# A change to a kernel

A Trainium2 kernel in Tile. Each change is traced through the code before it is run; then its result is given, and at the end why.

## The inputs

From the reference program:

~~~python
D_MODEL = 1024
BATCH = 1
SEQ = 1024
DEPTH = 1
DEC_BATCH = 1
DEC_SEQ = 512
PAST_LEN = 128
HEAD_DIM = 128
N_Q_HEADS = 8
N_KV_HEADS = 2
GROUP = N_Q_HEADS // N_KV_HEADS
Q_WIDTH = N_Q_HEADS * HEAD_DIM
KV_WIDTH = N_KV_HEADS * HEAD_DIM
WINDOW = 128
BLOCK = 128
ROT_DIM = HEAD_DIM // 4
ROPE_THETA = 500000.0
NEG_BIG = -1e30
LRU_WIDTH = 1280
LRU_BLOCKS = 10
LRU_BLOCK_DIM = LRU_WIDTH // LRU_BLOCKS
CONV_WIDTH = 4
CONV_PAD_LEFT = 2
LRU_C = 8.0
N_DIRS = 2
D_FF = ((8 * D_MODEL // 3 + 255) // 256) * 256
EPS = 1e-6
IN_WIDTH = Q_WIDTH + 2 * KV_WIDTH + 2 * LRU_WIDTH + 2 * D_MODEL
kernel_name = "hybrid_swa_rglru_parallel_encoder"
_drawn_inputs = setup_inputs
def setup_inputs(seed: int = 0) -> dict:
    key = jax.random.key(seed)
    ks = jax.random.split(key, 24)
    f32 = jnp.float32
    def nrm(k, shape, fan_in):
        return jax.random.normal(k, shape, f32) * (fan_in ** -0.5)
    def gain(k):
        return 1.0 + 0.05 * jax.random.normal(k, (DEPTH, D_MODEL), f32)
    a0 = jax.random.uniform(ks[12], (DEPTH, N_DIRS, LRU_WIDTH), f32, 0.9, 0.999)
    sig = a0 ** (1.0 / LRU_C)
    lam = jnp.log(sig) - jnp.log1p(-sig)
    return {
        "x_prompt": jax.random.normal(ks[0], (BATCH, SEQ, D_MODEL), f32),
        "x_sample": jax.random.normal(ks[1], (DEC_BATCH, DEC_SEQ, D_MODEL), f32),
        "norm_mix_pre": gain(ks[2]),
        "w_in": nrm(ks[3], (DEPTH, D_MODEL, IN_WIDTH), D_MODEL),
        "attn_sink": 0.5 * jax.random.normal(ks[4], (DEPTH, N_Q_HEADS), f32),
        "conv_w": nrm(ks[5], (DEPTH, CONV_WIDTH, LRU_WIDTH), CONV_WIDTH),
        "conv_b": 0.02 * jax.random.normal(ks[6], (DEPTH, LRU_WIDTH), f32),
        "lru_w_a": nrm(ks[7], (DEPTH, N_DIRS, LRU_BLOCKS, LRU_BLOCK_DIM, LRU_BLOCK_DIM), LRU_BLOCK_DIM),
        "lru_b_a": 0.02 * jax.random.normal(ks[8], (DEPTH, N_DIRS, LRU_WIDTH), f32),
        "lru_w_i": nrm(ks[9], (DEPTH, N_DIRS, LRU_BLOCKS, LRU_BLOCK_DIM, LRU_BLOCK_DIM), LRU_BLOCK_DIM),
        "lru_b_i": 0.02 * jax.random.normal(ks[10], (DEPTH, N_DIRS, LRU_WIDTH), f32),
        "lru_lambda": lam,
        "w_attn_proj": nrm(ks[13], (DEPTH, Q_WIDTH, D_MODEL), Q_WIDTH),
        "w_rec_proj": nrm(ks[14], (DEPTH, LRU_WIDTH, D_MODEL), LRU_WIDTH),
        "w_out": nrm(ks[15], (DEPTH, D_MODEL, D_MODEL), D_MODEL),
        "norm_mix_post": gain(ks[16]),
        "norm_ffn_pre": gain(ks[17]),
        "w_ffn_in": nrm(ks[18], (DEPTH, D_MODEL, 2 * D_FF), D_MODEL),
        "w_ffn_out": nrm(ks[19], (DEPTH, D_FF, D_MODEL), D_FF),
        "norm_ffn_post": gain(ks[20]),
    }
def setup_inputs(seed=0):
    import zlib
    import numpy as np
    out = dict(_drawn_inputs(seed))
    spreads = {}
    factors = {'attn_sink': 8.0, 'lru_b_a': 8.0, 'lru_b_i': 8.0}
    for name, (base, spread) in spreads.items():
        noise = np.random.default_rng([zlib.crc32(name.encode()), seed]).standard_normal(out[name].shape)
        drawn = base * np.exp(spread * noise) if base else spread * noise
        out[name] = __import__('jax').numpy.asarray(drawn.astype(out[name].dtype))
    for name, factor in factors.items():
        out[name] = (out[name] * factor).astype(out[name].dtype)
    return out
~~~

## The kernel

This version passes the check below.

~~~python
from contextlib import ExitStack
import numpy as np
import concourse.bass as bass
import concourse.tile as tile
from concourse import mybir
from concourse._compat import with_exitstack
F32 = mybir.dt.float32
F32R = mybir.dt.float32r
I32 = mybir.dt.int32
AF = mybir.ActivationFunctionType
ALU = mybir.AluOpType
PSUM = bass.MemoryType.PSUM
DRAM = bass.MemoryType.DRAM
D = 1024
KD = 8
T = 1536
CH = 512
SEQS = ((0, 1024), (1024, 512))
NB = 12
HD = 128
NQ = 8
NKV = 2
GRP = 4
NL = 10
FF = 2816
KF = 22
EPS = 1e-6
SCALE = 1.0 / float(np.sqrt(128.0))
NEG = -1e30
BLK_SEQ = [(0, 8)] * 8 + [(8, 12)] * 4
O_CONVW, O_CONVB, O_BA, O_BI, O_LAM = 0, 40, 50, 70, 90
O_NPRE, O_NPOST, O_NFFN, O_NFPOST, O_SINK = 110, 118, 126, 134, 142
NPAR = 150
LN2_HI = 0.693145751953125
LN2_LO = 1.42860682030941723212e-06
LOG2E = 1.4426950408889634
@with_exitstack
def layer(ctx, tc, xT, par, w_z, w_v, w_g, w_pa, w_pr, w_o, w_fi, w_fo, rope, cst, yT):
    nc = tc.nc
    pe, act, dve, pool, sp = nc.tensor, nc.scalar, nc.vector, nc.gpsimd, nc.sync
    ctx.enter_context(tc.manual_schedule())
    def f32(ap):
        return ap.bitcast(F32)
    dram = ctx.enter_context(tc.tile_pool(name="dram", bufs=1, space=DRAM))
    qsp = [dram.tile([128, T], F32, name=f"qsp{h}", tag=f"qsp{h}") for h in range(NQ)]
    ksp = [dram.tile([128, T], F32, name=f"ksp{h}", tag=f"ksp{h}") for h in range(NKV)]
    vsp = dram.tile([128, NB, 256], F32, name="vsp", tag="vsp")
    rsp = [dram.tile([128, T], F32, name=f"rsp{h}", tag=f"rsp{h}") for h in range(NL)]
    gsp = [dram.tile([128, T], F32, name=f"gsp{h}", tag=f"gsp{h}") for h in range(16)]
    asp = [dram.tile([128, T], F32, name=f"asp{h}", tag=f"asp{h}") for h in range(NQ)]
    const = ctx.enter_context(tc.tile_pool(name="const", bufs=1))
    P_ = const.tile([128, NPAR], F32, name="par")
    sp.dma_start(P_, par)
    cs = const.tile([128, 512], F32, name="cst")
    ident = cs[:, 0:128]
    mask = cs[:, 128:512]
    ones = const.tile([128, 128], F32, name="ones")
    dve.memset(ones, 1.0)
    lru = const.tile([128, 4, 20], F32, name="lru")
    negc, halfc = lru[:, 0, :], lru[:, 1, :]
    eps_t = const.tile([128, 1], F32, name="eps_t")
    dve.memset(eps_t, EPS)
    def rstd_from2(ps, out, t1, t2):
        act.activation(out, ps, AF.Abs_reciprocal_sqrt, bias=eps_t, scale=1.0 / D)
        dve.tensor_scalar(out=t2, in0=ps, scalar1=-0.5 / D, scalar2=-0.5 * EPS, op0=ALU.mult, op1=ALU.add)
        dve.tensor_tensor(out=t1, in0=out, in1=out, op=ALU.mult)
        dve.tensor_tensor(out=t1, in0=t1, in1=t2, op=ALU.mult)
        dve.scalar_tensor_tensor(out=out, in0=t1, scalar=1.5, in1=out, op0=ALU.add, op1=ALU.mult)
    def rstd_from(ps, out, t1, n):
        rstd_from2(ps[:, :n], out[:, :n], t1[:, :n], t1[:, n:2 * n])
    def softplus_const(pl):
        def t(nm):
            return pl.tile([128, 20], F32, name=nm)
        ay, kf, f, e, w, w2, p, r = (t(x) for x in ("ay", "kf", "fr", "ee", "ww", "w2", "pp", "rr"))
        ki = pl.tile([128, 20], I32, name="ki")
        lam = P_[:, O_LAM:O_LAM + 20]
        dve.tensor_scalar(out=ay, in0=lam, scalar1=-1.0, scalar2=None, op0=ALU.mult)
        dve.tensor_tensor(out=ay, in0=ay, in1=lam, op=ALU.max)
        dve.tensor_scalar(out=ay, in0=ay, scalar1=87.0, scalar2=None, op0=ALU.min)
        dve.tensor_scalar(out=kf, in0=ay, scalar1=LOG2E, scalar2=None, op0=ALU.mult)
        dve.tensor_copy(ki, kf)
        dve.tensor_copy(kf, ki)
        dve.tensor_scalar(out=f, in0=kf, scalar1=LN2_HI, scalar2=None, op0=ALU.mult)
        dve.tensor_tensor(out=f, in0=f, in1=ay, op=ALU.subtract)
        dve.scalar_tensor_tensor(out=f, in0=kf, scalar=LN2_LO, in1=f, op0=ALU.mult, op1=ALU.add)
        fact = [1.0]
        for j in range(1, 12):
            fact.append(fact[-1] * j)
        dve.tensor_scalar(out=p, in0=f, scalar1=1.0 / fact[11], scalar2=1.0 / fact[10],
                          op0=ALU.mult, op1=ALU.add)
        for j in range(9, -1, -1):
            dve.tensor_tensor(out=p, in0=p, in1=f, op=ALU.mult)
            dve.tensor_scalar(out=p, in0=p, scalar1=1.0 / fact[j], scalar2=None, op0=ALU.add)
        dve.tensor_scalar(out=kf, in0=kf, scalar1=-8388608.0, scalar2=127.0 * 8388608.0,
                          op0=ALU.mult, op1=ALU.add)
        dve.tensor_copy(ki, kf)
        dve.tensor_tensor(out=e, in0=p, in1=ki.bitcast(F32), op=ALU.mult)
        dve.tensor_scalar(out=w, in0=e, scalar1=2.0, scalar2=None, op0=ALU.add)
        dve.reciprocal(w, w)
        dve.tensor_tensor(out=w, in0=w, in1=e, op=ALU.mult)
        dve.tensor_tensor(out=w2, in0=w, in1=w, op=ALU.mult)
        dve.tensor_scalar(out=p, in0=w2, scalar1=1.0 / 19.0, scalar2=1.0 / 17.0,
                          op0=ALU.mult, op1=ALU.add)
        for j in (15.0, 13.0, 11.0, 9.0, 7.0, 5.0, 3.0):
            dve.tensor_tensor(out=p, in0=p, in1=w2, op=ALU.mult)
            dve.tensor_scalar(out=p, in0=p, scalar1=1.0 / j, scalar2=None, op0=ALU.add)
        dve.tensor_tensor(out=p, in0=p, in1=w2, op=ALU.mult)
        dve.tensor_tensor(out=p, in0=p, in1=w, op=ALU.mult)
        dve.tensor_tensor(out=p, in0=p, in1=w, op=ALU.add)
        dve.tensor_scalar(out=r, in0=lam, scalar1=-1.0, scalar2=0.0, op0=ALU.mult, op1=ALU.max)
        dve.scalar_tensor_tensor(out=r, in0=p, scalar=2.0, in1=r, op0=ALU.mult, op1=ALU.add)
        dve.tensor_scalar(out=negc, in0=r, scalar1=-8.0, scalar2=None, op0=ALU.mult)
        dve.tensor_scalar(out=halfc, in0=r, scalar1=4.0, scalar2=None, op0=ALU.mult)
    wp = ctx.enter_context(tc.tile_pool(name="wp", bufs=1))
    sides = {}
    def wpair(nm):
        t = wp.tile([128, 2, 1024], F32R, name=nm, tag="w", bufs=3)
        return t[:, 0, :], t[:, 1, :]
    def split(x, hi, lo, eng):
        act.activation(hi, x, AF.Copy)
        eng.tensor_tensor(out=lo, in0=x, in1=f32(hi), op=ALU.subtract)
    class Stream:
        def __init__(self, specs):
            self.specs, self.raws, self.hls = specs, {}, {}
            self.nl = self.ns = self.i = 0
        def load_to(self, j):
            while self.nl < min(j, len(self.specs)):
                src = self.specs[self.nl][0]
                n = src.shape[1]
                r = wp.tile([128, 1024], F32, name=f"wr{self.nl}", tag="wraw", bufs=3)
                sp.dma_start(r[:, :n], src)
                self.raws[self.nl] = r[:, :n]
                self.nl += 1
        def split_to(self, j):
            while self.ns < min(j, len(self.specs)):
                self.load_to(self.ns + 1)
                _, alloc, eng = self.specs[self.ns]
                x = self.raws.pop(self.ns)
                n = x.shape[1]
                hi, lo = alloc(f"w{self.ns}")
                split(x, hi[:, :n], lo[:, :n], eng)
                self.hls[self.ns] = (hi, lo)
                self.ns += 1
        def next(self, ls=2):
            self.split_to(self.i + 1)
            w = self.hls.pop(self.i)
            self.i += 1
            self.ahead(ls)
            return w
        def ahead(self, ls=2):
            self.split_to(self.i + ls)
            self.load_to(self.ns + 3)
    def mm3(ps, ws, rhs, start=True, stop=True):
        for _ in mm3_steps(ps, ws, rhs, start, stop):
            pass
    def mm3_steps(ps, ws, rhs, start=True, stop=True):
        n = len(ws)
        for k, (wh, wl) in enumerate(ws):
            xh, xl = rhs[k]
            pe.matmul(ps, wh, xh, start=start and k == 0, stop=False)
            pe.matmul(ps, wh, xl, start=False, stop=False)
            pe.matmul(ps, wl, xh, start=False, stop=stop and k == n - 1)
            yield
    def wk(w, nk=8, m=128):
        return [(w[0][:, k * m:(k + 1) * m], w[1][:, k * m:(k + 1) * m]) for k in range(nk)]
    ZK, ZQ, ZRX, ZRG, ZGA = 0, 2, 10, 20, 30
    NHALF = 4
    cpools = {}
    def unit(nm, tag="u1"):
        return cpools[tag].tile([128, 2, CH], F32R, name=nm, tag=tag)
    def upair(nm):
        return [unit(f"{nm}{x}").rearrange("p a b -> p (a b)") for x in "hl"]
    def bpair(nm):
        t = b0.tile([128, 2, 1024], F32R, name=nm, tag="bw", bufs=1)
        return t[:, 0, :], t[:, 1, :]
    specs = [(w_v[j], wpair, pool) for j in range(2)] + [(w_z[ZK], wpair, pool), (w_z[ZK + 1], bpair, pool)]
    specs += [(w_z[ZQ + j], wpair, pool) for j in range(NQ)]
    for n in range(NL):
        specs += [(w_z[ZRX + n], wpair, pool), (w_z[ZRG + n], wpair, pool), (w_g[n], wpair, pool)]
    specs += [(w_z[ZGA + j], wpair, pool) for j in range(16)]
    for c in range(3):
        for m in range(0, KD, 4):
            specs += [(w_pa[m + i], wpair, pool) for i in range(4)]
            for i in range(4):
                specs += [(w_pr[m + i, :, 0:1024], wpair, pool), (w_pr[m + i, :, 1024:1280], wpair, pool)]
        specs += [(w_o[m], wpair if m < 3 else upair, dve) for m in range(KD)]
        for j in range(KF):
            specs += [(w_fi[j], upair if 2 <= j < NHALF else wpair, pool),
                      (w_fi[KF + j], upair if 1 <= j < NHALF else wpair, pool)]
        for m in range(KD):
            specs += [(w_fo[m, :, 0:1024], wpair, pool), (w_fo[m, :, 1024:2048], wpair, pool),
                      (w_fo[m, :, 2048:2816], wpair, pool)]
    ws = Stream(specs)
    hp_cm = tc.tile_pool(name="hp", bufs=1, side="right")
    hp = hp_cm.__enter__()
    H = [[hp.tile([128, 2, CH], F32R, name=f"h{k}_{c}") for k in range(KD)] for c in range(3)]
    def hs(c, lo=0, hi=CH):
        return [(H[c][k][:, 0, lo:hi], H[c][k][:, 1, lo:hi]) for k in range(KD)]
    b0_cm = tc.tile_pool(name="b0", bufs=2, reuse_waits="tile")
    b0 = b0_cm.__enter__()
    ps0_cm = tc.tile_pool(name="ps0", bufs=6, space=PSUM)
    ps0 = ps0_cm.__enter__()
    xs = {}
    def load_x(c, k0, k1):
        for k in range(k0, k1):
            x = b0.tile([128, CH], F32, name=f"x{c}_{k}", tag="x", bufs=10)
            sp.dma_start(x, xT[k * 128:(k + 1) * 128, c * CH:(c + 1) * CH])
            xs[c, k] = x
    for hf in range(2):
        for k in range(KD):
            if hf == 0:
                xs[0, k] = b0.tile([128, CH], F32, name=f"x0_{k}", tag="x", bufs=10)
            sp.dma_start(xs[0, k][:, hf * 256:hf * 256 + 256], xT[k * 128:(k + 1) * 128, hf * 256:hf * 256 + 256])
        if hf == 0:
            ws.load_to(2)
    ws.load_to(3)
    load_x(1, 0, 2)
    rope_t = b0.tile([32, 2, 1024], F32, name="rope_t", bufs=1)
    sp.dma_start(rope_t, rope)
    sp.dma_start(cs, cst)
    def stats_in(c, t0=0, t1=CH):
        acc = b0.tile([128, CH], F32, name=f"acc{c}_{t0}", tag="acc")[:, t0:t1]
        for k in range(KD):
            x = xs[c, k][:, t0:t1]
            if k == 0:
                act.activation(acc, x, AF.Square)
            else:
                sq = b0.tile([128, CH], F32, name=f"sq{c}_{k}", tag="sq")[:, t0:t1]
                act.activation(sq, x, AF.Square)
                dve.tensor_tensor(out=acc, in0=acc, in1=sq, op=ALU.add)
        return acc
    def rstd_in(c, acc, n=CH):
        ps = ps0.tile([128, CH], F32, name=f"pst{c}", tag="st", bufs=1)
        pe.matmul(ps[:, :n], ones, acc, start=True, stop=True)
        rstd = b0.tile([128, CH], F32, name=f"rstd{c}", tag="rstd")
        t1 = b0.tile([128, 2 * CH], F32, name=f"nt{c}", tag="nt", bufs=1)
        rstd_from(ps, rstd, t1, n)
        return rstd[:, :n]
    def norm_in(c, rstd, t0=0, t1=CH, eng=pool):
        for k in range(KD + 1):
            if k < KD:
                hf = b0.tile([128, CH], F32, name=f"hf{c}_{k}", tag="hf", bufs=3)[:, :t1 - t0]
                dve.scalar_tensor_tensor(out=hf, in0=xs[c, k][:, t0:t1], scalar=P_[:, O_NPRE + k:O_NPRE + k + 1],
                                         in1=rstd, op0=ALU.mult, op1=ALU.mult)
            if k > 0:
                hi, lo = H[c][k - 1][:, 0, t0:t1], H[c][k - 1][:, 1, t0:t1]
                split(prev, hi, lo, eng)
            prev = hf
    def rope_evac(ps, dst, t0, n=CH):
        st = b0.tile([128, CH], F32, name="qst", tag="qst", bufs=3)[:, :n]
        act.activation(st, ps[:, :n], AF.Copy)
        sw = b0.tile([32, CH], F32, name="qsw", tag="qsw", bufs=1)[:, :n]
        p0 = t0 % 1024
        dve.stream_shuffle(sw, st[0:32, :], mask=list(range(16, 32)) + list(range(16)))
        dve.tensor_tensor(out=sw, in0=sw, in1=rope_t[:, 1, p0:p0 + n], op=ALU.mult)
        dve.tensor_tensor(out=st[0:32, :], in0=st[0:32, :], in1=rope_t[:, 0, p0:p0 + n], op=ALU.mult)
        dve.tensor_tensor(out=st[0:32, :], in0=st[0:32, :], in1=sw, op=ALU.add)
        pool.dma_start(dst[:, t0:t0 + n], st)
    def v_block(b):
        ps = ps0.tile([128, 256], F32, name=f"psv{b}", tag="z")
        xr = []
        for k in range(KD):
            wt, o = wvt[k // 4], (k % 4) * 256
            xr.append((wt[0][:, o:o + 256], wt[1][:, o:o + 256]))
        mm3(ps, hs(b // 4, (b % 4) * 128, (b % 4) * 128 + 128), xr)
        st = b0.tile([128, 256], F32, name="vst", tag="vst", bufs=3)
        act.activation(st, ps, AF.Copy)
        pool.dma_start(vsp[:, b, :], st)
    def k_part(j, t0, n):
        ps = ps0.tile([128, CH], F32, name=f"psk{j}_{t0}", tag="z")
        c, o = t0 // CH, t0 % CH
        mm3(ps[:, :n], wk(wkq[j]), hs(c, o, o + n))
        rope_evac(ps, ksp[j], t0, n)
    acc = stats_in(0, 0, 256)
    rstd = rstd_in("0a", acc, 256)
    wvt = [ws.next(0) for _ in range(2)]
    norm_in(0, rstd, 0, 256, dve)
    acc = stats_in(0, 256, 512)
    v_block(0)
    v_block(1)
    rstd = rstd_in("0b", acc, 256)
    wkq = [ws.next(0) for _ in range(2)]
    norm_in(0, rstd, 256, 512, dve)
    load_x(1, 2, 8)
    acc = stats_in(1)
    for j in range(2):
        k_part(j, 0, 256)
    v_block(2)
    v_block(3)
    rstd = rstd_in(1, acc)
    norm_in(1, rstd)
    load_x(2, 0, 8)
    for j in range(2):
        k_part(j, 256, 256)
    acc = stats_in(2)
    for b in range(4, 8):
        v_block(b)
    rstd = rstd_in(2, acc)
    norm_in(2, rstd)
    for j in range(2):
        k_part(j, 512, CH)
    for b in range(8, 12):
        v_block(b)
    ws.ahead(2)
    for j in range(2):
        k_part(j, 1024, CH)
    softplus_const(b0)
    for dst in qsp:
        w = ws.next()
        for c in range(3):
            ps = ps0.tile([128, CH], F32, name=f"psq{c}", tag="z")
            mm3(ps, wk(w), hs(c))
            rope_evac(ps, dst, c * CH)
    ps0_cm.__exit__(None, None, None)
    b0_cm.__exit__(None, None, None)
    la_cm = tc.tile_pool(name="la", bufs=1, reuse_waits="tile")
    la = la_cm.__enter__()
    psA_cm = tc.tile_pool(name="psA", bufs=8, space=PSUM, reuse_waits="tile")
    psA = psA_cm.__enter__()
    rx = la.tile([128, 1541], F32, name="rx")
    pool.memset(rx[:, 0:2], 0.0)
    pool.memset(rx[:, 1026:1028], 0.0)
    pool.memset(rx[:, 1540:1541], 0.0)
    RXC = (2, 514, 1028)
    RXS = ((0, 0, 1024), (1026, 1024, 512))
    def chain_gates(n, gps, xc):
        R, I = {}, {}
        for d in range(2):
            for nm, dic, off in (("r", R, O_BA), ("i", I, O_BI)):
                dic[d] = la.tile([128, T], F32, name=f"{nm}{n}_{d}", tag=f"{nm}{d}")
                for c in range(3):
                    act.activation(dic[d][:, c * CH:(c + 1) * CH], gps[(d, nm, c)], AF.Sigmoid,
                                   bias=P_[:, off + d * NL + n:off + d * NL + n + 1])
            dve.tensor_tensor(out=I[d], in0=I[d], in1=xc, op=ALU.mult)
        return R, I
    def chain_coeffs(n, R, I):
        S = {}
        for d in range(2):
            S[d] = la.tile([128, T], F32, name=f"s{n}_{d}", tag=f"s{d}")
            act.activation(S[d], R[d], AF.Tanh, scale=halfc[:, d * NL + n:d * NL + n + 1])
        for d in range(2):
            act.activation(R[d], R[d], AF.Exp, scale=negc[:, d * NL + n:d * NL + n + 1])
        for d in range(2):
            act.activation(S[d], S[d], AF.Sqrt)
        for d in range(2):
            dve.tensor_tensor(out=I[d], in0=I[d], in1=S[d], op=ALU.mult)
            dve.scalar_tensor_tensor(out=I[d], in0=R[d], scalar=1.0, in1=I[d], op0=ALU.add, op1=ALU.mult)
        return S
    def chain_scan(n, R, I, S):
        for d in range(2):
            for s0, sl in SEQS:
                o, a, u = (x[:, s0:s0 + sl] for x in (S[d], R[d], I[d]))
                if d == 1:
                    o, a, u = o[:, ::-1], a[:, ::-1], u[:, ::-1]
                dve.tensor_tensor_scan(out=o, data0=a, data1=u, initial=0.0, op0=ALU.mult, op1=ALU.add)
    def chain_out(n, S, gel):
        pool.tensor_tensor(out=S[0], in0=S[0], in1=S[1], op=ALU.add)
        pool.tensor_tensor(out=gel, in0=S[0], in1=gel, op=ALU.mult)
        pool.dma_start(rsp[n], gel)
    pend = None
    for n in range(NL):
        w = ws.next()
        pss = []
        for c in range(3):
            ps = psA.tile([128, CH], F32, name=f"prx{n}_{c}", tag="z")
            mm3(ps, wk(w), hs(c))
            pss.append(ps)
        if pend:
            pend += (chain_coeffs(*pend[:3]),)
        for c in range(3):
            act.activation(rx[:, RXC[c]:RXC[c] + CH], pss[c], AF.Copy)
        xc = la.tile([128, T], F32, name=f"xc{n}", tag="xc")
        xh = la.tile([128, T], F32R, name=f"xh{n}", tag="xh")
        xl = la.tile([128, T], F32R, name=f"xl{n}", tag="xl")
        cw = [P_[:, O_CONVW + 4 * n + j:O_CONVW + 4 * n + j + 1] for j in range(4)]
        for r0, s0, sl in RXS:
            dve.tensor_scalar(out=xc[:, s0:s0 + sl], in0=rx[:, r0:r0 + sl], scalar1=cw[0],
                              scalar2=P_[:, O_CONVB + n:O_CONVB + n + 1], op0=ALU.mult, op1=ALU.add)
            for j in range(1, 4):
                dve.scalar_tensor_tensor(out=xc[:, s0:s0 + sl], in0=rx[:, r0 + j:r0 + j + sl], scalar=cw[j],
                                         in1=xc[:, s0:s0 + sl], op0=ALU.mult, op1=ALU.add)
            act.activation(xh[:, s0:s0 + sl], xc[:, s0:s0 + sl], AF.Copy)
        for r0, s0, sl in RXS:
            dve.tensor_tensor(out=xl[:, s0:s0 + sl], in0=xc[:, s0:s0 + sl], in1=f32(xh[:, s0:s0 + sl]),
                              op=ALU.subtract)
        if pend:
            chain_scan(*pend[:3], pend[4])
        w = ws.next()
        gel = la.tile([128, T], F32, name=f"gel{n}", tag="gel", bufs=2)
        for c in range(3):
            ps = psA.tile([128, CH], F32, name=f"prg{n}_{c}", tag="z")
            mm3(ps, wk(w), hs(c))
            act.activation(gel[:, c * CH:(c + 1) * CH], ps, AF.Gelu_apprx_tanh)
        w = ws.next()
        if pend:
            chain_out(n - 1, pend[4], pend[3])
        gps = {}
        for j in range(4):
            for c in range(3):
                ps = psA.tile([128, CH], F32, name=f"pg{n}_{j}_{c}", tag="z")
                mm3(ps, [(w[0][:, j * 128:(j + 1) * 128], w[1][:, j * 128:(j + 1) * 128])],
                    [(xh[:, c * CH:(c + 1) * CH], xl[:, c * CH:(c + 1) * CH])])
                gps[(j // 2, "ri"[j % 2], c)] = ps
        pend = (n, *chain_gates(n, gps, xc), gel)
    def gates():
        for j in range(16):
            w = ws.next()
            for c in range(3):
                ps = cpools["zps"](f"pgt{j}_{c}")
                for _ in mm3_steps(ps, wk(w), hs(c)):
                    yield
                st = cpools["zst"](f"gst{j}_{c}")
                act.activation(st, ps, AF.Copy)
                pool.dma_start(gsp[j][:, c * CH:(c + 1) * CH], st)
    ga = gates()
    cpools["zps"] = lambda nm: psA.tile([128, CH], F32, name=nm, tag="z")
    cpools["zst"] = lambda nm: la.tile([128, CH], F32, name=nm, tag="x" + "hlc"[int(nm[-1])])
    S_last = chain_coeffs(*pend[:3])
    ZA = 26
    for i in range(24):
        next(ga)
    chain_scan(*pend[:3], S_last)
    for i in range(24, ZA):
        next(ga)
    chain_out(NL - 1, S_last, pend[3])
    psA_cm.__exit__(None, None, None)
    la_cm.__exit__(None, None, None)
    b1_cm = tc.tile_pool(name="b1", bufs=2, reuse_waits="tile")
    b1 = b1_cm.__enter__()
    ps1_cm = tc.tile_pool(name="ps1", bufs=1, space=PSUM, reuse_waits="tile")
    ps1 = ps1_cm.__enter__()
    CHB = [(0, 5), (3, 8), (8, 12)]
    GROUPS = [(kv, c) for c in range(3) for kv in range(2)]
    def att_load(kv, c):
        b_lo, b_hi = CHB[c]
        nb = b_hi - b_lo
        def load(nm, src):
            r = b1.tile([128, 640], F32, name=f"{nm}{kv}{c}", tag="braw", bufs=2)
            n = src.shape[1] * (src.shape[2] if len(src.shape) > 2 else 1)
            sp.dma_start(r[:, :n] if len(src.shape) == 2 else r[:, :n].rearrange("p (b d) -> p b d", d=128), src)
            return r[:, :n]
        def qsrc(g):
            return qsp[kv * GRP + g][:, c * CH:(c + 1) * CH]
        kr = load("kr", ksp[kv][:, b_lo * 128:b_hi * 128])
        vr = load("vr", vsp[:, b_lo:b_hi, kv * 128:(kv + 1) * 128])
        yield
        kh = b1.tile([128, 2, 640], F32R, name=f"kh{kv}{c}", tag="kh", bufs=1)
        split(kr, kh[:, 0, :nb * 128], kh[:, 1, :nb * 128], dve)
        qr = [load("qr0", qsrc(0))]
        yield
        vh = b1.tile([128, 2, 640], F32R, name=f"vh{kv}{c}", tag="vh", bufs=2)
        split(vr, vh[:, 0, :nb * 128], vh[:, 1, :nb * 128], dve)
        qr.append(load("qr1", qsrc(1)))
        yield
        qs = []
        for g in range(GRP):
            qh = b1.tile([128, 2, CH], F32R, name=f"qh{kv}{c}{g}", tag="qh", bufs=6)
            split(qr[g], qh[:, 0, :], qh[:, 1, :], dve)
            qs.append(qh)
            if g < 2:
                qr.append(load(f"qr{g + 2}", qsrc(g + 2)))
            if g < GRP - 1:
                yield
        yield {"b_lo": b_lo, "k": kh, "v": vh.rearrange("p a (b d) -> p a b d", d=128), "q": qs}
    def att_scores(kv, c, b, d, out):
        s0, s1 = BLK_SEQ[b]
        w0, w1 = max(b - 1, s0), min(b + 2, s1)
        n = (w1 - w0) * 128
        mo = (w0 - (b - 1)) * 128
        sm = b1.tile([128, 4, 4], F32, name=f"sm{kv}{b}", tag="sm", bufs=4)
        Ps = []
        for g in range(GRP):
            ps = ps1.tile([128, 384], F32, name=f"pss{kv}{b}{g}", tag="s", bufs=2)
            qo = (b - 4 * c) * 128
            ko = (w0 - d["b_lo"]) * 128
            qh, kh = d["q"][g], d["k"]
            mm3(ps[:, :n], [(qh[:, 0, qo:qo + 128], qh[:, 1, qo:qo + 128])],
                [(kh[:, 0, ko:ko + n], kh[:, 1, ko:ko + n])])
            p = b1.tile([128, 384], F32, name=f"p{kv}{b}{g}", tag="p", bufs=5)
            dve.tensor_tensor_reduce(out=p[:, :n], in0=ps[:, :n], in1=mask[:, mo:mo + n], scale=SCALE,
                                     scalar=P_[:, O_SINK + kv * GRP + g:O_SINK + kv * GRP + g + 1],
                                     op0=ALU.add, op1=ALU.max, accum_out=sm[:, 0, g:g + 1])
            dve.tensor_scalar(out=sm[:, 0, g:g + 1], in0=sm[:, 0, g:g + 1], scalar1=-1.0, scalar2=None, op0=ALU.mult)
            act.activation(p[:, :n], p[:, :n], AF.Exp, bias=sm[:, 0, g:g + 1], accum_out=sm[:, 1, g:g + 1])
            Ps.append(p)
            yield
        dve.tensor_tensor(out=sm[:, 2, :], in0=P_[:, O_SINK + kv * GRP:O_SINK + (kv + 1) * GRP], in1=sm[:, 0, :],
                          op=ALU.add)
        act.activation(sm[:, 2, :], sm[:, 2, :], AF.Exp)
        dve.tensor_tensor(out=sm[:, 3, :], in0=sm[:, 1, :], in1=sm[:, 2, :], op=ALU.add)
        dve.reciprocal(sm[:, 3, :], sm[:, 3, :])
        for g in range(GRP):
            dve.tensor_scalar(out=Ps[g][:, :n], in0=Ps[g][:, :n], scalar1=sm[:, 3, g:g + 1], scalar2=None, op0=ALU.mult)
        out.append((kv, c, b, w0, w1, Ps, d))
    def att_trans(kv, c, b, w0, w1, Ps, d, out):
        pts = []
        for j in range(w1 - w0):
            pt = ps1.tile([128, 512], F32, name=f"pt{kv}{b}{j}", tag="t", bufs=2)
            for g in range(GRP):
                pe.transpose(pt[:, g * 128:(g + 1) * 128], Ps[g][:, j * 128:(j + 1) * 128], ident)
            p2 = b1.tile([128, 2, 512], F32R, name=f"p2{kv}{b}{j}", tag="p2", bufs=3)
            act.activation(p2[:, 0, :], pt, AF.Copy)
            dve.tensor_tensor(out=p2[:, 1, :], in0=pt, in1=f32(p2[:, 0, :]), op=ALU.subtract)
            pts.append(p2)
            yield
        out.append((kv, c, b, w0, w1, pts, d))
    def att_pv(kv, c, b, w0, w1, pts, d):
        ps = ps1.tile([128, 512], F32, name=f"po{kv}{b}", tag="o", bufs=1)
        vh = d["v"]
        o = w0 - d["b_lo"]
        for _ in mm3_steps(ps, [(vh[:, 0, o + j, :], vh[:, 1, o + j, :]) for j in range(w1 - w0)],
                           [(p[:, 0, :], p[:, 1, :]) for p in pts]):
            yield
        st = b1.tile([128, GRP, 128], F32, name=f"ast{kv}{b}", tag="ast", bufs=2)
        act.activation(st, ps.rearrange("p (g q) -> p g q", q=128), AF.Copy)
        for g in range(GRP):
            pool.dma_start(asp[kv * GRP + g][:, b * 128:(b + 1) * 128], st[:, g, :])
    def attention():
        d = None
        ld = att_load(*GROUPS[0])
        for _ in range(7):
            d = next(ld)
            yield
        s1 = None
        for i, (kv, c) in enumerate(GROUPS):
            for b in range(4 * c, 4 * c + 4):
                o1, o2 = [], []
                if s1 is not None:
                    for _ in att_trans(*s1, o2):
                        if b == 4 * c:
                            d = next(ld, None) or d
                        yield
                if b == 4 * c:
                    for x in ld:
                        d = x or d
                yield from att_scores(kv, c, b, d, o1)
                s1 = o1[0]
                if o2:
                    for _ in att_pv(*o2[0]):
                        if b == 4 * c + 3 and i + 1 < len(GROUPS):
                            next(ld)
                        yield
                if b == 4 * c + 1 and i + 1 < len(GROUPS):
                    ld = att_load(*GROUPS[i + 1])
                    next(ld)
        o2 = []
        yield from att_trans(*s1, o2)
        yield from att_pv(*o2[0])
    def split_unit(x, u):
        split(x, u[:, 0, :], u[:, 1, :], dve)
        return u[:, 0, :], u[:, 1, :]
    at = attention()
    A_STEPS = 7 + 6 * 16 + 68 + 68 + 1
    Z0, Z_STEPS = 60, 13 * 24
    cpools["zps"] = lambda nm: ps1.tile([128, CH], F32, name=nm, tag="z", bufs=3)
    cpools["zst"] = lambda nm: b1.tile([128, CH], F32, name=nm, tag="gst", bufs=2)
    for i in range(ZA, Z0):
        next(ga)
    ia = 0
    for i in range(Z_STEPS - Z0):
        next(ga)
        while ia * (Z_STEPS - Z0) < (i + 1) * A_STEPS and ia < A_STEPS:
            next(at, None)
            ia += 1
    for _ in at:
        pass
    b1_cm.__exit__(None, None, None)
    pre_cm = tc.tile_pool(name="pre", bufs=1, reuse_waits="tile")
    pre = pre_cm.__enter__()
    def ar_src(c, k):
        return (asp[k] if k < 8 else rsp[k - 8])[:, c * CH:(c + 1) * CH]
    AR, raws = [], []
    cpools["zst"] = lambda nm: pre.tile([128, CH], F32, name=nm, tag="gst", bufs=2)
    for i in range(3 * 24):
        next(ga, None)
        if i % 4 == 0 and i < 64:
            r = pre.tile([128, CH], F32, name=f"arr{i}", tag="arr", bufs=2)
            sp.dma_start(r, ar_src(0, i // 4))
            raws.append(r)
        if i % 4 == 3 and len(AR) < 16:
            k = len(AR)
            AR.append(split_unit(raws[k], pre.tile([128, 2, CH], F32R, name=f"ar0_{k}")))
    for _ in ga:
        pass
    ps1_cm.__exit__(None, None, None)
    hp_cm.__exit__(None, None, None)
    cp = ctx.enter_context(tc.tile_pool(name="cp", bufs=1, side="right", reuse_waits="tile"))
    u2p = ctx.enter_context(tc.tile_pool(name="u2", bufs=10, side="right", reuse_waits="tile"))
    psC = ctx.enter_context(tc.tile_pool(name="psC", bufs=7, space=PSUM, reuse_waits="tile"))
    cpools["u2"] = u2p
    def t2(nm, tag, bufs):
        return cp.tile([128, CH], F32, name=nm, tag=tag, bufs=bufs)
    def th(nm, tag, bufs):
        return cp.tile([128, 256], F32, name=nm, tag=tag, bufs=bufs)
    def halves(u, hf):
        return u[0][:, hf * 256:(hf + 1) * 256], u[1][:, hf * 256:(hf + 1) * 256]
    class Norm:
        def __init__(self, nm, n):
            self.nm, self.n, self.k = nm, n, 0
            self.acc = [th(f"acc{nm}{i}", "acc", 2) for i in range(n // 256)]
        def square(self, src):
            self.sq = []
            for i, a in enumerate(self.acc):
                sq = a if self.k == 0 else th(f"sq{self.nm}", "sq", 3)
                act.activation(sq, src[:, i * 256:(i + 1) * 256], AF.Square)
                self.sq.append(sq)
            self.k += 1
        def accumulate(self, eng=dve):
            for a, sq in zip(self.acc, self.sq):
                if sq is not a:
                    eng.tensor_tensor(out=a, in0=a, in1=sq, op=ALU.add)
        def add(self, src, eng):
            self.square(src)
            self.accumulate(eng)
        def rstd(self):
            n = 256 * len(self.acc)
            ps = psC.tile([128, CH], F32, name=f"st{self.nm}", tag="st", bufs=1)
            for i, a in enumerate(self.acc):
                pe.matmul(ps[:, i * 256:(i + 1) * 256], ones, a, start=True, stop=True)
            r = t2(f"r{self.nm}", "rst", 1)[:, :n]
            t1 = t2(f"t{self.nm}", "gat", 4)
            if n == 256:
                rstd_from(ps, r, t1, n)
            else:
                t3 = t2(f"u{self.nm}", "gat", 4)
                rstd_from2(ps, r, t1, t3)
            return r
    def both_norms(c, hf, mix, X, H2, n1):
        sl = slice(hf * 256, (hf + 1) * 256)
        r = n1.rstd()
        yield
        n2 = Norm(f"b{c}{hf}", 256)
        for m in range(KD + 2):
            if m < KD:
                dve.tensor_tensor(out=mix[m][:, sl], in0=mix[m][:, sl], in1=r, op=ALU.mult)
            if 0 < m <= KD:
                dve.tensor_tensor(out=X[m - 1][:, sl], in0=X[m - 1][:, sl], in1=mix[m - 1][:, sl], op=ALU.add)
            if m > 1:
                n2.accumulate()
            if 0 < m <= KD:
                n2.square(X[m - 1][:, sl])
            if m % 2 == 1:
                yield
        r = n2.rstd()
        yield
        prev = None
        for m in range(KD + 1):
            if m < KD:
                h = th(f"hf{c}{hf}{m}", "sq", 3)
                dve.scalar_tensor_tensor(out=h, in0=X[m][:, sl], scalar=P_[:, O_NFFN + m:O_NFFN + m + 1], in1=r,
                                         op0=ALU.mult, op1=ALU.mult)
            if m > 0:
                split(prev, H2[m - 1][:, 0, sl], H2[m - 1][:, 1, sl], dve)
            prev = h
            if m % 2 == 0 and m:
                yield
    def last_norm(c, fo, X, n3):
        r = n3.rstd()
        yield
        for m in range(KD):
            dve.tensor_tensor(out=fo[m], in0=fo[m], in1=r, op=ALU.mult)
            pool.tensor_tensor(out=fo[m], in0=fo[m], in1=X[m], op=ALU.add)
            sp.dma_start(yT[m * 128:(m + 1) * 128, c * CH:(c + 1) * CH], fo[m])
            yield
    def ar_load(c, ahead):
        while len(raws) < min(len(AR) + ahead, 18):
            r = t2(f"arr{c}_{len(raws)}", "gat", 4)
            sp.dma_start(r, ar_src(c, len(raws)))
            raws.append(r)
    fin = iter(())
    for c in range(3):
        c0, c1 = c * CH, (c + 1) * CH
        def ar_next():
            ar_load(c, 1)
            k = len(AR)
            AR.append(split_unit(raws[k], unit(f"ar{c}_{k}", "u1" if c else "u2")))
            ar_load(c, 2)
        def g_load(m):
            g1, g2 = t2(f"ga{c}_{m}", "gat", 4), t2(f"gr{c}_{m}", "gat", 4)
            sp.dma_start(g1, gsp[m][:, c0:c1])
            sp.dma_start(g2, gsp[8 + m][:, c0:c1])
            return g1, g2
        M = []
        gnext = None
        for m in range(0, KD, 4):
            pas = []
            for i in range(4):
                w = ws.next()
                ps = psC.tile([128, CH], F32, name=f"pa{c}_{m + i}", tag="z")
                mm3(ps, wk(w), AR[:8])
                pas.append(ps)
                if m == 0:
                    for _ in range(4):
                        if len(AR) < 18:
                            ar_next()
                next(fin, None)
                next(fin, None)
            for i in range(4):
                g1, g2 = gnext or g_load(m + i)
                gnext = g_load(m + i + 1) if m + i < KD - 1 else None
                act.activation(g1, g1, AF.Sigmoid)
                act.activation(g2, g2, AF.Sigmoid)
                w1 = ws.next()
                ps = psC.tile([128, CH], F32, name=f"pr{c}_{m + i}", tag="z")
                mm3(ps, wk(w1), AR[8:16], stop=False)
                w2 = ws.next()
                mm3(ps, wk(w2, 2), AR[16:18], start=False)
                dve.tensor_tensor(out=g1, in0=g1, in1=pas[i], op=ALU.mult)
                dve.tensor_tensor(out=g2, in0=g2, in1=ps, op=ALU.mult)
                dve.tensor_tensor(out=g2, in0=g2, in1=g1, op=ALU.add)
                u = unit(f"M{c}_{m + i}", "u2")
                act.activation(u[:, 0, :], g2, AF.Copy)
                dve.tensor_tensor(out=u[:, 1, :], in0=g2, in1=f32(u[:, 0, :]), op=ALU.subtract)
                M.append((u[:, 0, :], u[:, 1, :]))
                next(fin, None)
        for _ in fin:
            pass
        if c == 0:
            pre_cm.__exit__(None, None, None)
            cpools["u1"] = ctx.enter_context(tc.tile_pool(name="u1", bufs=20, reuse_waits="tile"))
        AR, raws = [], []
        X = []
        for m in range(KD):
            x = t2(f"xr{c}_{m}", "x2", 8)
            sp.dma_start(x, xT[m * 128:(m + 1) * 128, c0:c1])
            X.append(x)
        mix = [t2(f"mx{c}_{m}", "mx", 8) for m in range(KD)]
        H2 = None
        wo = []
        gen = iter(())
        STEPS = (1, 1, 2, 1, 1, 1, 2, 2)
        for hf in range(2):
            n1 = Norm(f"a{c}{hf}", 256)
            for m in range(KD):
                if hf == 0:
                    wo.append(ws.next(min(2, KD - 1 - m)))
                ps = psC.tile([128, CH], F32, name=f"pw{c}_{hf}{m}", tag="z")
                mm3(ps[:, :256], wk(wo[m]), [halves(u, hf) for u in M])
                act.activation(mix[m][:, hf * 256:(hf + 1) * 256], ps[:, :256], AF.Copy,
                               scale=P_[:, O_NPOST + m:O_NPOST + m + 1])
                n1.add(ps[:, :256], dve)
                for _ in range(STEPS[m]):
                    next(gen, None)
                if hf and m in (3, 5, 7):
                    ws.ahead((m - 1) // 2)
            for _ in gen:
                pass
            if hf == 0:
                H2 = [unit(f"H2{c}_{m}") for m in range(KD)]
            gen = both_norms(c, hf, mix, X, H2, n1)
        Fr = []
        def glu(j, hf, pg, pu, u):
            sl = slice(0, CH) if hf is None else slice(hf * 256, (hf + 1) * 256)
            n = CH if hf is None else 256
            s = t2(f"sl{c}_{j}", "gat", 4)[:, :n]
            act.activation(s, pg[:, :n], AF.Silu)
            dve.tensor_tensor(out=s, in0=s, in1=pu[:, :n], op=ALU.mult)
            act.activation(u[:, 0, sl], s, AF.Copy)
            dve.tensor_tensor(out=u[:, 1, sl], in0=s, in1=f32(u[:, 0, sl]), op=ALU.subtract)
        H2r = [(u[:, 0, :], u[:, 1, :]) for u in H2]
        wf = []
        for hf in range(2):
            late = []
            for j in range(NHALF):
                if hf == 0:
                    Fr.append(unit(f"F{c}_{j}", "u2"))
                    wf.append([])
                if hf == 0:
                    for i in range(2):
                        wf[j].append(ws.next(min(3, 2 * (NHALF - j) - 1 - i)))
                pgu = [psC.tile([128, CH], F32, name=f"fh{c}_{j}{i}", tag="z") for i in range(2)]
                gens = [mm3_steps(pgu[i][:, :256], wk(wf[j][i]), [halves(u, hf) for u in H2r]) for i in range(2)]
                if j == 0:
                    for _ in zip(*gens, strict=True):
                        pass
                    for _ in range(STEPS[0] + STEPS[1] if hf == 0 else 0):
                        next(gen, None)
                else:
                    for i in range(2):
                        for _ in gens[i]:
                            pass
                        for _ in range(STEPS[2 * j + i] if hf == 0 else 0):
                            next(gen, None)
                late.append((j, hf, *pgu, Fr[j]))
                if hf or j >= 2:
                    for x in late:
                        glu(*x)
                    late = []
                if hf:
                    ws.ahead(2)
            for _ in gen:
                pass
        for j in range(NHALF, KF):
            pgu = []
            for i in range(2):
                w = ws.next()
                ps = psC.tile([128, CH], F32, name=f"ff{c}_{j}{i}", tag="z")
                mm3(ps, wk(w), H2r)
                pgu.append(ps)
            Fr.append(unit(f"F{c}_{j}", "u2" if j < 10 else "u1"))
            glu(j, None, *pgu, Fr[j])
        Fs = [(u[:, 0, :], u[:, 1, :]) for u in Fr]
        n3 = Norm(f"c{c}", CH)
        fo = [t2(f"fo{c}_{m}", "mx", 8) for m in range(KD)]
        for m in range(KD):
            ps = psC.tile([128, CH], F32, name=f"pf{c}_{m}", tag="z")
            for i in range(3):
                w = ws.next()
                mm3(ps, wk(w, (8, 8, 6)[i]), Fs[8 * i:8 * i + 8], start=i == 0, stop=i == 2)
            act.activation(fo[m], ps, AF.Copy, scale=P_[:, O_NFPOST + m:O_NFPOST + m + 1])
            n3.add(ps, pool if m < KD - 1 else dve)
            if c < 2:
                ar_load(c + 1, 2)
                k = len(AR)
                AR.append(split_unit(raws[k], unit(f"ar{c + 1}_{k}")))
        fin = last_norm(c, fo, X, n3)
    for _ in fin:
        pass
def _wtiles(w, mt=128):
    k, m = w.shape
    return np.ascontiguousarray(
        w.reshape(k // 128, 128, m // mt, mt).transpose(2, 1, 0, 3)).reshape(m // mt, 128, (k // 128) * mt)
def _cols(v):
    return np.ascontiguousarray(v.reshape(-1, 128).T)
def kernel(**inputs):
    import concourse.bacc as bacc
    from concourse.bass_utils import run_bass_kernel_spmd
    a = {k: np.asarray(v) for k, v in inputs.items()}
    x = np.concatenate([a["x_prompt"][0], a["x_sample"][0]], axis=0)
    xT = np.ascontiguousarray(x.T)
    w_in = a["w_in"][0]
    wt = _wtiles(w_in)
    order = list(range(8, 10)) + list(range(0, 8)) + list(range(12, 48))
    w_z = np.ascontiguousarray(wt[order])
    w_v = np.ascontiguousarray(
        w_in[:, 1280:1536].reshape(2, 4, 128, 256).transpose(0, 2, 1, 3)).reshape(2, 128, 1024)
    ga = np.stack([a["lru_w_a"][0], a["lru_w_i"][0]], axis=1)
    w_g = np.ascontiguousarray(ga.transpose(2, 3, 0, 1, 4)).reshape(10, 128, 512)
    sink = np.broadcast_to(a["attn_sink"][0][None, :], (128, 8))
    conv_w = a["conv_w"][0].reshape(4, 10, 128).transpose(2, 1, 0).reshape(128, 40)
    par = np.ascontiguousarray(np.concatenate([
        conv_w, _cols(a["conv_b"][0]), _cols(a["lru_b_a"][0]), _cols(a["lru_b_i"][0]), _cols(a["lru_lambda"][0]),
        _cols(a["norm_mix_pre"][0]), _cols(a["norm_mix_post"][0]), _cols(a["norm_ffn_pre"][0]),
        _cols(a["norm_ffn_post"][0]), sink], axis=1))
    half = 16
    inv = np.power(500000.0, -(np.arange(half, dtype=np.float32) / np.float32(half)).astype(np.float64)).astype(np.float32)
    pos = np.arange(1024).astype(np.float32)
    ang = (inv[:, None] * pos[None, :]).astype(np.float64)
    co, si = np.cos(ang).astype(np.float32), np.sin(ang).astype(np.float32)
    rope = np.ascontiguousarray(np.stack([np.concatenate([co, co]), np.concatenate([-si, si])], axis=1))
    q = np.arange(128)[:, None]
    k = np.arange(384)[None, :] - 128
    mask = np.where(np.abs(k - q) <= 128, np.float32(0), np.float32(NEG)).astype(np.float32)
    cst = np.ascontiguousarray(np.concatenate(
        [np.eye(128, dtype=np.float32), mask], axis=1))
    arrays = {
        "xT": xT, "par": par, "w_z": w_z, "w_v": w_v, "w_g": w_g,
        "w_pa": _wtiles(a["w_attn_proj"][0]), "w_pr": _wtiles(a["w_rec_proj"][0]),
        "w_o": _wtiles(a["w_out"][0]), "w_fi": _wtiles(a["w_ffn_in"][0]), "w_fo": _wtiles(a["w_ffn_out"][0]),
        "rope": rope, "cst": cst,
    }
    nc = bacc.Bacc("TRN2", target_bir_lowering=False, num_devices=1)
    args = [nc.dram_tensor(n, v.shape, mybir.dt.from_np(v.dtype), kind="ExternalInput").ap() for n, v in arrays.items()]
    args.append(nc.dram_tensor("yT", (D, T), F32, kind="ExternalOutput").ap())
    with tile.TileContext(nc) as tc:
        layer(tc, *args)
    r = run_bass_kernel_spmd(nc, [arrays], core_ids=[0])
    y = np.ascontiguousarray(r.results[0]["yT"].T)
    return (np.ascontiguousarray(y[:1024]).reshape(1, 1024, 1024), np.ascontiguousarray(y[1024:]).reshape(1, 512, 1024))
~~~

## The check

Each version is built for the chip and then run in the instruction-level simulator with its race detector on. The run must end, and the outputs must be finite and agree with the reference within bounds. A version can fail by a data race, a semaphore race, a deadlock, NaN or inf, wrong values, a read of memory that it has not written, or a refusal by the build. The simulator fills memory that was never written with NaN and refuses most reads of bytes that still belong to an earlier tile. Tile gives a tile its slot at its first write; tiles of one tag take their slots in the order in which the code first writes them, while other ready work may be reordered; a deadlock over slots is found when the kernel is built.

## Change 1, to the kernel above

~~~diff
--- before.py
+++ after.py
@@ -429,6 +429,8 @@
     b1 = b1_cm.__enter__()
     ps1_cm = tc.tile_pool(name="ps1", bufs=1, space=PSUM, reuse_waits="tile")
     ps1 = ps1_cm.__enter__()
+    psz_cm = tc.tile_pool(name="psz", bufs=3, space=PSUM, reuse_waits="tile")
+    psz = psz_cm.__enter__()
     CHB = [(0, 5), (3, 8), (8, 12)]
     GROUPS = [(kv, c) for c in range(3) for kv in range(2)]
     def att_load(kv, c):
@@ -552,7 +554,7 @@
     at = attention()
     A_STEPS = 7 + 6 * 16 + 68 + 68 + 1
     Z0, Z_STEPS = 60, 13 * 24
-    cpools["zps"] = lambda nm: ps1.tile([128, CH], F32, name=nm, tag="z", bufs=3)
+    cpools["zps"] = lambda nm: psz.tile([128, CH], F32, name=nm, tag="z")
     cpools["zst"] = lambda nm: b1.tile([128, CH], F32, name=nm, tag="gst", bufs=2)
     for i in range(ZA, Z0):
         next(ga)
@@ -582,6 +584,7 @@
             AR.append(split_unit(raws[k], pre.tile([128, 2, CH], F32R, name=f"ar0_{k}")))
     for _ in ga:
         pass
+    psz_cm.__exit__(None, None, None)
     ps1_cm.__exit__(None, None, None)
     hp_cm.__exit__(None, None, None)
     cp = ctx.enter_context(tc.tile_pool(name="cp", bufs=1, side="right", reuse_waits="tile"))
@@ -659,8 +662,9 @@
         yield
         for m in range(KD):
             dve.tensor_tensor(out=fo[m], in0=fo[m], in1=r, op=ALU.mult)
-            pool.tensor_tensor(out=fo[m], in0=fo[m], in1=X[m], op=ALU.add)
-            sp.dma_start(yT[m * 128:(m + 1) * 128, c * CH:(c + 1) * CH], fo[m])
+            eng = pool if m % 2 else dve
+            eng.tensor_tensor(out=fo[m], in0=fo[m], in1=X[m], op=ALU.add)
+            (pool if c < 2 else sp).dma_start(yT[m * 128:(m + 1) * 128, c * CH:(c + 1) * CH], fo[m])
             yield
     def ar_load(c, ahead):
         while len(raws) < min(len(AR) + ahead, 18):
@@ -694,7 +698,8 @@
                         if len(AR) < 18:
                             ar_next()
                 next(fin, None)
-                next(fin, None)
+                if m == 0 and i == 3:
+                    gnext = g_load(0)
             for i in range(4):
                 g1, g2 = gnext or g_load(m + i)
                 gnext = g_load(m + i + 1) if m + i < KD - 1 else None
@@ -728,7 +733,7 @@
         H2 = None
         wo = []
         gen = iter(())
-        STEPS = (1, 1, 2, 1, 1, 1, 2, 2)
+        STEPS = (1, 2, 3, 0, 0, 1, 2, 2)
         for hf in range(2):
             n1 = Norm(f"a{c}{hf}", 256)
             for m in range(KD):
@@ -758,38 +763,45 @@
             act.activation(u[:, 0, sl], s, AF.Copy)
             dve.tensor_tensor(out=u[:, 1, sl], in0=s, in1=f32(u[:, 0, sl]), op=ALU.subtract)
         H2r = [(u[:, 0, :], u[:, 1, :]) for u in H2]
-        wf = []
+        wf, late = [], []
         for hf in range(2):
-            late = []
             for j in range(NHALF):
                 if hf == 0:
                     Fr.append(unit(f"F{c}_{j}", "u2"))
-                    wf.append([])
-                if hf == 0:
-                    for i in range(2):
-                        wf[j].append(ws.next(min(3, 2 * (NHALF - j) - 1 - i)))
+                    wf.append([ws.next(0) for _ in range(2)])
                 pgu = [psC.tile([128, CH], F32, name=f"fh{c}_{j}{i}", tag="z") for i in range(2)]
                 gens = [mm3_steps(pgu[i][:, :256], wk(wf[j][i]), [halves(u, hf) for u in H2r]) for i in range(2)]
                 if j == 0:
-                    for _ in zip(*gens, strict=True):
+                    for k, _ in enumerate(zip(*gens, strict=True)):
+                        if k == 4 and hf == 0:
+                            next(gen)
+                else:
+                    for _ in gens[0]:
                         pass
-                    for _ in range(STEPS[0] + STEPS[1] if hf == 0 else 0):
-                        next(gen, None)
+                if hf == 0:
+                    for _ in range((2, 2, 0, 0)[j]):
+                        next(gen)
+                    if j < NHALF - 1:
+                        ws.ahead(1)
+                for _ in gens[1]:
+                    pass
+                late.append((j, hf, *pgu, Fr[j]))
+                if hf == 0:
+                    for _ in range((0, 1, 1, 0)[j]):
+                        next(gen)
+                    ws.ahead(2 if j < NHALF - 1 else 1)
+                    if j >= 2:
+                        glu(*late.pop(0))
+                    if j == 3:
+                        next(gen)
+                        next(gen)
+                        glu(*late.pop(0))
+                        for _ in gen:
+                            pass
                 else:
-                    for i in range(2):
-                        for _ in gens[i]:
-                            pass
-                        for _ in range(STEPS[2 * j + i] if hf == 0 else 0):
-                            next(gen, None)
-                late.append((j, hf, *pgu, Fr[j]))
-                if hf or j >= 2:
-                    for x in late:
-                        glu(*x)
-                    late = []
-                if hf:
+                    while late:
+                        glu(*late.pop(0))
                     ws.ahead(2)
-            for _ in gen:
-                pass
         for j in range(NHALF, KF):
             pgu = []
             for i in range(2):
~~~

### Trace

1. Hunks in order.
   - (a) New PSUM pool `psz`, bufs=3, opened after `ps1`.
   - (b) `zps` draws from `psz` instead of `ps1` tag "z".
   - (c) `psz` is exited before `ps1`.
   - (d) `last_norm`: odd/even engine for the add of `X[m]`; the store is issued from `pool` when c < 2.
   - (e) One `next(fin)` is dropped in the `pa` loop, and `gnext = g_load(0)` is issued at m=0, i=3 (tag "gat", bufs 4).
   - (f) `STEPS` becomes (1,2,3,0,0,1,2,2).
   - (g) The half-width FFN loop is rewritten: weight fetch `ws.next(0)` plus `ws.ahead`, placement of `next(gen)`, and `late` carried over both halves. It touches tags "w" (3 slots), "u1" (20), psC "z" (7), "gat" and the H2 halves.

2. PSUM budget for (a) to (c). `ps1` keeps "s" 2, "t" 2 and "o" 1, each at most one bank: 5 banks. `psz` has 3, so the total is 8, the whole of a partition by the Trainium skill's PSUM page. The `psA` pool is exited before and `psC` opened after. The exits are last-in first-out. `ga` is drained by `for _ in ga: pass` before the exit, so no z tile is requested from a closed pool. This closes.

3. Hunk (d). `fo[m]` is SBUF fp32. In `last_norm` its writers are DVE, then pool or DVE, then a DMA reads it. All of these are tile accesses that Tile orders. No operand is in PSUM, so GpSimd is legal. The "mx" slots are next written by the next chunk's `mix`, after `for _ in fin: pass` has emitted every store. Closed.

4. Hunk (e). `last_norm` has 1 + 8 = 9 yields. Available `next(fin)` calls are 8 in the `pa` loops (4 per m) and 8 in the `pr` loops, with a drain after; all have the default None. Does `g_load(0)` overfill "gat"? At m=0, i=3 all 18 AR raws are already split, and the `t1`, `t3` of `n3.rstd()` were used up at the first `next(fin)`. So g(0) takes 2 slots and g(1) 2 slots, and g(2) is requested at i=1, after g(0)'s last read in i=0. `gnext or g_load(m + i)` picks the tuple for tile 0, and at m=4 it holds g_load(4). Closed.

5. Yields of `both_norms`: 1 after the first rstd; m = 1,3,5,7,9 give 5; 1 after the second rstd; m = 2,4,6,8 give 4: 11 in all. `STEPS` sums to 11 as before, and `for _ in gen` follows. In the FFN loop bare `next(gen)` is called 1 (k == 4), then 2 and 2 (j = 0, 1), then 1 and 1 (j = 1, 2), then 2 at j=3: 9 ≤ 11, so no StopIteration. The H2 half for hf=1 is finished by the drain at j=3, before the hf=1 matmuls are emitted. Closed as to values.

6. psC "z" in hf=0: j=0,1,2 hold 6 banks. `glu(*late.pop(0))` at j=2 releases two. j=3 takes one free bank and one released. Then glu 1 and 2 run, tile 3 stays in `late`, and hf=1 j=0 adds two: 4 live. The popped tuple carries its own hf=0, so the right half of `Fr[3]` is written before `Fs` reads it. Closed.

7. Weight stream. Which slots do the half-width weights hold? From `specs`: `w_fi[j]` uses upair for 2 <= j < 4, and `w_fi[KF + j]` for 1 <= j < 4. So `wf[0][0]`, `wf[0][1]` and `wf[1][0]` are wpair tiles, three in tag "w" with `bufs=3`. The other five are upairs: 10 "u1" units. Each is read in hf=0 and again in hf=1.

   Let index 0 be `w_fi[0]`. After w_o at hf=1, m=7, `ws.ahead(3)` has split indices 0, 1, 2: the three wpairs.
   - j=0: two `next(0)`, i=2. `ahead(1)` wants 3, already there. `ahead(2)` splits index 3 (upair).
   - j=1: i=4. `ahead(1)` splits 4, `ahead(2)` splits 5.
   - j=2: i=6. Indices 6 and 7 are split. All eight weights are now split.
   - j=3: two `next(0)`, i=8. The middle `ahead` is skipped. Then `ws.ahead(2 if j < NHALF - 1 else 1)` is `ahead(1)`: `split_to(9)`, so index 8 is split here.

8. Index 8 is `w_fi[4]`: `2 <= 4 < NHALF` is false, so it is a wpair, the fourth in "w". Its first write is `act.activation(hi, x, AF.Copy)` in `split`. The slot must come from the oldest of the three, `wf[0][0]`, which is read again by the matmuls of hf=1, j=0, emitted later. Could a "w" slot be free otherwise? Only if one of the three were finished in hf=0. `wk(wf[j][i])` is used in both halves, so none is.

   The former code ended with `min(3, 2 * (NHALF - j) - 1 - i)`, which is 0 at j=3, i=1 and 1 at j=3, i=0. It never went past index 7 in hf=0, and `ws.ahead(2)` began only after an hf=1 matmul. The new line goes one past that limit.

9. Does the waiting write close a cycle? At the time of `ahead(1)` in j=3, gen has been advanced 1+2+2+1+1 = 7 times, just to the second rstd. The H2 writes of the second half (`split(prev, H2[m - 1][:, 0, sl], ...)`) are still to be emitted: they follow in the two `next(gen)` and the drain. Their hi parts are ACT instructions, behind the copy of `w_fi[4]`.

   So: the ACT copy of `w_fi[4]` waits for the release of `wf[0][0]`; the release waits for PE in hf=1, j=0; PE reads H2 columns 256:512; those need ACT copies that come later in ACT's order. With ScalarE's strict FIFO queue, as the Trainium skill's PSUM page says, nothing passes the head. That is a cycle, on the first chunk c=0.

10. Could reordering dissolve it? The data edges alone have no cycle: if the scheduler put the H2 copies ahead of the `w_fi[4]` split, the kernel would go on. The kernel opens with `tc.manual_schedule()`, which points to emission order being kept, and the former cap at index 7 fits that reading. The printed lines do not show the builder's rule, so a small chance remains.

11. Remaining: the "u1" count at c=0. H2 takes 8 units and the w_o upairs 10 of 20. The FFN upairs take 2 free ones, then those of w_o, whose hf=1 reads are already emitted. Closed.

12. Weighing: PSUM space, yields, glu order and gat slots close. The fault is the split of `w_fi[4]` at hf=0, j=3, requesting a fourth "w" tile while all three are held for hf=1, with the H2 work for hf=1 queued behind it. The forecast is a slot deadlock, found when the kernel is built.

Verdict before the run: it deadlocks (chance of passing: 10 in 100).

### Result

The version deadlocked.

~~~text
DeadlockException: Deadlock detected!
Tile w98_9908 (needed by I-9909, InstActivation from kernel.py::120) is waiting for a slot of tag 'w' of pool 'wp' (bufs=3); all of that tag's slots are held by w90_9440, w91_9512, w92_9607.
Tile wr101_9911 (needed by I-9912, InstDMACopy from kernel.py::131) is waiting for a slot of tag 'wraw' of pool 'wp' (bufs=3); all of that tag's slots are held by wr100_9850, wr98_9778, wr99_9811.
If the tiles on a line above must be live at the same time, raise bufs= for their tag or give some of them another tag.
  line 877, in kernel: with tile.TileContext(nc) as tc:
~~~

## Trying a fix

Steps 7 to 9 found this fault: `w98` is `w_fi[4]`, and `w90`, `w91`, `w92` are `wf[0][0]`, `wf[0][1]`, `wf[1][0]`. `wr101` waits on `wr98`, the source of that blocked split. The repair tried here keeps the hf=0 look-ahead at j=3 from passing `w97`.

~~~diff
--- before.py
+++ after.py
@@ -790,5 +790,5 @@
                     for _ in range((0, 1, 1, 0)[j]):
                         next(gen)
-                    ws.ahead(2 if j < NHALF - 1 else 1)
+                    ws.ahead(2 if j < NHALF - 1 else 0)
                     if j >= 2:
                         glu(*late.pop(0))
~~~

At j=3 `ahead(0)` splits nothing new and its loads are already issued. The hf=1, j=0 `ws.ahead(2)` then splits `w98` and `w99` after the matmuls that last read `w90` and `w91`, and `w100` follows the last read of `w92`. The H2 copies precede those splits. At most seven psC "z" banks and four "gat" slots are needed. A second fault hidden by the build stop, such as one in the rearranged norms, remains a modest risk. Chance of passing: 88 in 100.

The patched version passed the check.

The run confirms that capping the look-ahead at j=3 lets the build finish and all checks pass; the patched version was not run on a chip. The patch cures the fault. It gives up only the early split of `w98`, for which no slot could free in time, and the load of `w101` issued with it, and keeps the rest of the change. The other hunks passed together, so none is proven alone. The cap is not the only conceivable mend: the message also names more `bufs=` for the tag or another tag for some of its tiles, and neither was tried.

## Why change 1 failed

A slot of a tag goes to a new tile only after the last use of an earlier one, and a use that stands behind the waiting write on an engine whose order `tc.manual_schedule()` fixes, or that needs work standing there, cannot come. Tile's slot rule and the order of ScalarE's instructions, in which the second-half H2 copies stay behind the waiting copy of `w_fi[4]`, together decide the case. Before the change, the argument of `ws.next` fell to 0 by the last fetch of hf=0, so the look-ahead ended with the half-width weights.

On a chip. The build stops while the instructions are being ordered, so no program exists and nothing reaches a chip.

The trace in hindsight. Steps 7 to 9 decided it, and they hold: they fixed the three held wpairs, found that `ahead(1)` at j=3 runs `split_to(9)`, and placed the second-half H2 copies behind the blocked split. Step 10 left open whether reordering could dissolve the wait. The result settles that doubt: no reordering rescued the split. The waiting `wr101` was not foreseen, but it follows from the same line. The trace named no second fault, and the patched version showed none.

To carry over. When a weight stream's look-ahead is rewritten around a loop that reads the same weights twice, run the stream index through the last trip and check whether the next entry falls into a tag whose slots are all still needed by the second pass, and whether work which that pass needs stands behind the waiting write.
